# A change to a kernel

A Trainium2 kernel in raw Bass. Each change is traced through the code before it is run; then its result is given, and at the end why.

## The inputs

From the reference program:

~~~python
D_MODEL = 1024
BATCH = 1
SEQ = 512
DEPTH = 1
CHUNK = 64
D_MIX = D_MODEL
HEAD_DIM = 64
D_CONV = D_MIX // 2
D_SPATIAL = D_MIX - D_CONV
N_CONV_GROUPS = D_CONV // HEAD_DIM
N_SP_HEADS = D_SPATIAL // HEAD_DIM
N_MIX_HEADS = N_CONV_GROUPS + N_SP_HEADS
CONV_WIDTH = 3
SP_BLOCK = 128
D_IN = 3 * D_CONV + 2 * D_SPATIAL
N_EXPERTS = 16
N_EXPERT_GROUPS = 4
EXPERTS_PER_GROUP = N_EXPERTS // N_EXPERT_GROUPS
TOP_K = 2
D_EXPERT = D_MODEL // 2
N_ADA = 6
EPS = 1e-6
kernel_name = "hybrid_conv_gmlp_grouped_moe_adaln"
_drawn_inputs = setup_inputs
def setup_inputs(seed: int = 0) -> dict:
    key = jax.random.key(seed)
    ks = jax.random.split(key, 20)
    f32 = jnp.float32
    nrm = lambda k, shape, s: jax.random.normal(k, shape, f32) * s
    return {
        "x": nrm(ks[0], (BATCH, SEQ, D_MODEL), 1.0),
        "c": nrm(ks[1], (BATCH, D_MODEL), 1.0),
        "w_ada": nrm(ks[2], (DEPTH, D_MODEL, N_ADA * D_MODEL), 0.2 * D_MODEL ** -0.5),
        "b_ada": nrm(ks[3], (DEPTH, N_ADA * D_MODEL), 0.02),
        "norm1_g": 1.0 + nrm(ks[4], (DEPTH, D_MODEL), 0.02),
        "norm2_g": 1.0 + nrm(ks[5], (DEPTH, D_MODEL), 0.02),
        "w_in": nrm(ks[6], (DEPTH, D_MODEL, D_IN), D_MODEL ** -0.5),
        "conv_w": nrm(ks[7], (DEPTH, CONV_WIDTH, D_CONV), CONV_WIDTH ** -0.5),
        "conv_b": nrm(ks[8], (DEPTH, D_CONV), 0.02),
        "sp_norm_g": 1.0 + nrm(ks[9], (DEPTH, D_SPATIAL), 0.02),
        "sp_w": nrm(ks[10], (DEPTH, N_SP_HEADS, SP_BLOCK, SP_BLOCK), SP_BLOCK ** -0.5),
        "sp_b": 1.0 + nrm(ks[11], (DEPTH, N_SP_HEADS, SP_BLOCK), 0.02),
        "mix_out_g": 1.0 + nrm(ks[12], (DEPTH, D_MIX), 0.02),
        "w_out": nrm(ks[13], (DEPTH, D_MIX, D_MODEL), D_MIX ** -0.5),
        "router_w": nrm(ks[14], (D_MODEL, N_EXPERTS), D_MODEL ** -0.5),
        "router_b": nrm(ks[15], (N_EXPERTS,), 0.01),
        "exp_w_gate": nrm(ks[16], (DEPTH, N_EXPERTS, D_MODEL, D_EXPERT), D_MODEL ** -0.5),
        "exp_w_up": nrm(ks[17], (DEPTH, N_EXPERTS, D_MODEL, D_EXPERT), D_MODEL ** -0.5),
        "exp_w_down": nrm(ks[18], (DEPTH, N_EXPERTS, D_EXPERT, D_MODEL), D_EXPERT ** -0.5),
        "final_g": 1.0 + nrm(ks[19], (D_MODEL,), 0.02),
    }
def setup_inputs(seed=0):
    import zlib
    import numpy as np
    out = dict(_drawn_inputs(seed))
    spreads = {}
    factors = {'norm1_g': 8.0,
     'norm2_g': 7.048,
     'conv_b': 64.0,
     'sp_norm_g': 8.0,
     'sp_b': 8.0,
     'mix_out_g': 8.0,
     'router_b': 4.941,
     'final_g': 7.967}
    for name, (base, spread) in spreads.items():
        noise = np.random.default_rng([zlib.crc32(name.encode()), seed]).standard_normal(out[name].shape)
        drawn = base * np.exp(spread * noise) if base else spread * noise
        out[name] = __import__('jax').numpy.asarray(drawn.astype(out[name].dtype))
    for name, factor in factors.items():
        out[name] = (out[name] * factor).astype(out[name].dtype)
    return out
~~~

## The kernel

This version passes the check below. Parts that the changes do not touch are left out, as marked.

~~~python
from contextlib import ExitStack
import concourse.bass as bass
from concourse import mybir
ALU = mybir.AluOpType
ACT = mybir.ActivationFunctionType
F32 = mybir.dt.float32
F32R = mybir.dt.float32r
F16 = mybir.dt.float16
I32 = mybir.dt.int32
AX = mybir.AxisListType
P = 128
BANK = 512
EPS = 1e-6
BIG = 1e30
def trunk_kernel(nc, x, c, w_ada, b_ada, norm1_g, norm2_g, w_in, conv_w, conv_b, sp_norm_g, sp_w,
                 sp_b, mix_out_g, w_out, router_w, router_b, exp_w_gate, exp_w_up, exp_w_down,
                 final_g, out):
    _, SEQ, D = x.shape
    E = router_w.shape[1]
    F = exp_w_gate.shape[3]
    T = SEQ // P
    CAP_TILES = SEQ // P
    K = D // P
# ... lines 24 to 29 left out
    G = 4
# ... lines 31 to 40 left out
    FIRST_MOE_PIECE = 28
# ... lines 42 to 51 left out
    KB = 1024
    RING_AT = BASE
    SPLIT_AT = RING_AT + RING * UNIT * 4
    X_AT = SPLIT_AT + SLOTS * 2 * PIECE * 4
    HT_AT = X_AT + T * D * 4
    A_AT = HT_AT + 32 * KB
    B_AT, C_AT = A_AT + 8 * KB, A_AT + 16 * KB
    S_AT = A_AT + 24 * KB
    CONST_AT = S_AT + 6 * KB
    def at(name, offset, shape, dt):
        return nc.alloc_sbuf_tensor_at(name, shape, dt, offset=offset)
# ... lines 63 to 65 left out
    xs = at("xs", X_AT, [P, T, D], F32)
# ... lines 67 to 78 left out
    conv_std = at("conv_std", B_AT + 4 * KB, [P, SEQ], F32)
    conv_r = at("conv_r", B_AT + 6 * KB, [P, SEQ], F32)
    ones_row = at("ones_row", B_AT, [P, P], F32)
    g2_b = at("g2_b", C_AT, [P, D], F32)
    g1_b = at("g1_b", C_AT + 4 * KB, [P, D], F32)
    scale2_b = at("scale2_b", A_AT, [P, D], F32)
    shift2_b = at("shift2_b", A_AT + 4 * KB, [P, D], F32)
    h2_tok = at("h2_tok", B_AT, [P, 2, D], F32)
    wsT = at("wsT", S_AT, [P, H, P], F32)
    spg_b = at("spg_b", S_AT + 4 * KB, [P, DS], F32)
    ada1 = at("ada1", S_AT, [P, BANK], F32)
    ada2 = at("ada2", S_AT + 2 * KB, [P, BANK], F32)
    n2_row = at("n2_row", S_AT + 4 * KB, [P, BANK], F32)
    diag2 = at("diag2", S_AT, [P, T, P], F32)
    comb = at("comb", S_AT + 2 * KB, [P, T * E], F32)
    h2T = at("h2T", HT_AT, [P, K, SEQ], F32)
    xT_hi = at("xT_hi", HT_AT + 16 * KB, [P, K, P], F32R)
# ... lines 96 to 107 stand in the diff
        t = at(name, late[0], [parts, cols], dt)
        late[0] += -(-cols * (2 if dt == F16 else 4) // 32) * 32
        return t
    rankm = keep_late("rankm", T * E, F32)
    w_tok = keep_late("w_tok", 2 * T, F32)
    row_of = keep_late("row_of", 2 * T, I32)
    tok_of = keep_late("tok_of", E, I32)
    tok_now = keep_late("tok_now", 2, I32)
    slot_iota = keep_late("slot_iota", P, F32)
    tok_id = keep_late("tok_id", T, F16)
    over = keep_late("over", 64, I32)
    low_tri = keep_late("low_tri", P, F16)
    ones16 = keep_late("ones16", P, F16)
    rb_b = keep_late("rb_b", E, F32)
    mask16 = keep_late("mask16", T * E, F16)
    assert late[0] <= C_AT + 6 * KB
    head_ones4 = at("head_ones4", A_AT + 2 * KB, [P, P], F32)
# ... lines 125 to 142 left out
    ident = keep("ident", P)
# ... lines 144 to 153 left out
    with ExitStack() as ctx:
        bank = ctx.enter_context(nc.psum_tensor("bank", [P, 8, BANK], F32))
        def sem(name):
            return ctx.enter_context(nc.semaphore(name))
        h2_dram = nc.dram_tensor("h2_dram", [SEQ, D], F32).ap()
        y_dram = nc.dram_tensor("y_dram", [E * P, D], F32).ap()
        landed = [sem(f"unit_landed{s}") for s in range(RING)]
        x_in = [sem(f"x_in{t}") for t in range(T)]
        vec_in, ws_in, spg_in, n2_in, rw_in, rb_in, fin_in = map(sem, (
            "vectors_in", "w_s_in", "sp_gain_in", "norm2_row_in", "router_w_in", "router_b_in", "final_gain_in"))
        ada_b_in = [sem(f"ada_bias_in{q}") for q in range(3)]
        hi_ready, lo_pool, lo_dve, piece_used, ada_used = map(sem, (
            "hi_ready", "lo_by_pool", "lo_by_dve", "piece_used", "ada_unit_used"))
        step, pool_step = sem("dve_step"), sem("pool_step")
        consts, s_eps, s_ho, s_hones, s_expT, s_expand, s_ones, s_late = map(sem, (
            "identity_ready", "eps_ready", "head_ones_set", "head_ones_ready", "expand_turned", "expand_ready",
            "ones_row_ready", "late_constants"))
        s_vT, s_vcols, s_silu_c, s_ws_masked, s_wsT, s_wsT_sb = map(sem, (
# ... lines 172 to 178 stand in the diff
            "gelu_done", "v_squares", "v_rms", "v_normed", "c_ready", "v_mixed", "sp_gated"))
        s_z, s_spsq, s_spred, s_spstd, s_spn = map(sem, ("ch_ready", "sp_squares", "sp_sums", "sp_rms", "sp_normed"))
        s_y, s_ysq, s_nsum, s_nstd, s_rc, s_exp = map(sem, (
            "conv_y_ready", "conv_squares", "conv_sums", "conv_rms", "conv_r_ready", "conv_r_spread"))
        s_spT, s_sphi, s_yT = map(sem, ("sp_turned", "sp_hi_ready", "y_split"))
        s_adaq, s_bc, s_bcev, s_cols2, s_mod2 = map(sem, (
            "ada_rows_ready", "row_spread", "row_kept", "columns2_turned", "mod2_ready"))
        s_x1, s_sq2, s_std2, s_diag2, s_x2T, s_h2T, s_lgT, s_lgTs, s_lg, s_exp2 = map(sem, (
            "x1_ready", "x1_squares", "x1_rms", "diag2_ready", "x1_turned", "h2T_ready", "logits_done", "logits_kept",
            "logits_turned", "router_exp"))
        s_h2a, s_h2b = sem("h2_scaled"), sem("h2_shifted")
        s_h2st = [sem("h2_stored0"), sem("h2_stored1")]
        s_mask, s_rank, s_oh, s_idx, s_tok, s_route = map(sem, (
            "mask_ready", "rank_done", "onehot_ready", "tokens_found", "tok_of_ready", "routing_done"))
        gathered = [sem("tokens_gathered0"), sem("tokens_gathered1")]
        s_xrTh, s_xThi, s_xTlo, s_silu, s_act, s_fT, s_fThi, s_fTlo, s_yev = map(sem, (
            "tokens_turned", "xT_hi_ready", "xT_lo_ready", "silu_done", "act_ready", "act_turned", "fT_hi_ready",
            "fT_lo_ready", "outputs_kept"))
        ov_in, ov_h2_in, ov_pe, ov_dve, ov_silu, ov_over = map(sem, (
            "overflow_weights_in", "overflow_tokens_in", "overflow_pe", "overflow_dve", "overflow_silu", "overflow_over"))
        y_stored = [sem("outputs_stored0"), sem("outputs_stored1")]
        s_back = [sem(f"outputs_back{t}") for t in range(T)]
        s_t1, s_t2, s_sq3, s_t3, s_r3, s_t4, out_st = map(sem, (
            "x1_y1_added", "x2_ready", "x2_squares", "x2_rms", "x2_r_ready", "out_ready", "out_stored"))
        def rt(n):
# ... lines 204 to 210 stand in the diff
            if b < 3:
                eng.wait_ge(s_chunk, 3 * n + b + 1)
            else:
                eng.wait_ge(piece_used, 4 * n + 4)
# ... lines 215 to 219 left out
        def ada_third(u):
            return next((q for q in range(3) if ada_units[q] <= u < ada_units[q] + K), None)
        def chunk_unit(p):
            return chunk_units[p // 4] + (p % 4) // 2
        def moe_piece(h, n):
            return FIRST_MOE_PIECE + 8 + STEP_PIECES * h + n
# ... lines 226 to 232 left out
        def overflow(eng, tile, skip, before=None, expert=None):
            eng.wait_ge(s_route, 1)
# ... lines 235 to 252 left out
        def _(sp):
            def freed(u):
# ... lines 255 to 260 left out
                else:
                    n = 2 * (u - FIRST_MOE_UNIT) + 2
                    sp.wait_ge(lo_pool, FIRST_MOE_PIECE + pool_count(n))
# ... lines 264 to 308 left out
            def load_step(i, h, store=True):
                for n in range(STEP_UNITS):
                    sp.wait_ge(piece_used, i * (2 * STEP_PIECES) + (moe_piece(h, 2 * n + 1) + 1))
# ... lines 312 to 339 left out
            sp.dma_start(fin_b[:], final_g.rearrange("(a d) -> a d", a=1).broadcast_to([P, D])).then_inc(fin_in, 16)
# ... lines 341 to 345 left out
        def _(pool):
            nc.gpsimd.memset(ident[:], 0.0).then_inc(pool_step, 1)
            pool.wait_ge(pool_step, 1)
            nc.gpsimd.affine_select(out=ident[:], in_=ident[:], compare_op=ALU.not_equal, fill=1.0,
                                    base=0, pattern=[[-1, P]], channel_multiplier=1).then_inc(consts, 1)
            nc.gpsimd.memset(ada0[:], 0.0).then_inc(s_zeroed, 1)
# ... lines 352 to 355 left out
            def gather(e, parity, count, before=None):
                nc.gpsimd.tensor_copy(tok_now[:, parity:parity + 1], tok_of[:, bass.ds(e, 1)]).then_inc(pool_step, 1)
# ... lines 358 to 363 left out
            for p in range(FIRST_MOE_PIECE):
                if p == 14:
                    pool.wait_ge(s_mixed, 4)
                    nc.gpsimd.memset(ada1[:], 0.0).then_inc(s_zeroed, 1)
                    nc.gpsimd.memset(ada2[:], 0.0).then_inc(s_zeroed, 1)
                low(p, p + 1)
            pool.wait_ge(s_x1, 2 * T)
            nc.gpsimd.iota(slot_iota[:], pattern=[[1, P]], base=0, channel_multiplier=0,
                           allow_small_or_imprecise_dtypes=True).then_inc(s_late, 1)
            nc.gpsimd.iota(tok_id[:], pattern=[[P, T]], base=0, channel_multiplier=1,
                           allow_small_or_imprecise_dtypes=True).then_inc(s_late, 1)
            nc.gpsimd.memset(ones16[:], 1.0).then_inc(s_late, 1)
            pool.wait_ge(s_late, 3)
            nc.gpsimd.affine_select(out=low_tri[:], in_=ones16[:], compare_op=ALU.is_gt, fill=0.0,
                                    base=0, pattern=[[1, P]], channel_multiplier=-1).then_inc(s_late, 1)
            for t in range(T):
                pool.wait_ge(s_h2a, t + 1)
                nc.gpsimd.tensor_tensor(h2_tok[:, t % 2, :], h2_tok[:, t % 2, :], shift2_b[:], ALU.add).then_inc(s_h2b, 1)
                pool.wait_ge(s_h2b, t + 1)
                pool.dma_start(h2_dram[t * P:(t + 1) * P, :], h2_tok[:, t % 2, :]).then_inc(s_h2st[t % 2], 16)
# ... lines 384 to 394 stand in the diff
                def low_of(n):
                    low(moe_piece(h, n), i * 24 + (moe_piece(h, n) + 1))
                if fetch:
# ... lines 398 to 413 left out
            pool.wait_ge(s_route, 1)
# ... lines 415 to 422 left out
        def _(act_e):
# ... lines 424 to 428 left out
            for t in range(T):
                act_e.dma_start(xs[:, t, :], x[0, t * P:(t + 1) * P, :]).then_inc(x_in[t], 16)
            act_e.dma_start(spg_b[:], sp_norm_g.broadcast_to([P, DS])).then_inc(spg_in, 16)
            act_e.wait_ge(s_vcols, 1)
            nc.scalar.activation(vcols[:, 0:K], vcols[:, 0:K], ACT.Silu).then_inc(s_silu_c, 1)
            act_e.wait_ge(s_eps, 1)
            for t in range(T):
                act_e.wait_ge(x_in[t], 16)
                nc.scalar.activation(square1[:], xs[:, t, :], ACT.Square, accum_out=ss1[:, t:t + 1]).then_inc(s_sq1, 1)
                act_e.wait_ge(s_sq1, t + 1)
            nc.scalar.activation(ss1, ss1, ACT.Sqrt, bias=epsc, scale=1.0 / D).then_inc(s_std1, 1)
            def high(p, u, i=0):
                if p % 2 == 0:
                    act_e.wait_ge(landed[u % RING], i * 16 + 16 * (u // RING + 1))
                if not (isinstance(i, int) and p < SLOTS):
                    act_e.wait_ge(piece_used, i * 24 + (p - SLOTS + 1))
# ... lines 445 to 448 left out
            act_e.wait_ge(s_zeroed, 1)
# ... lines 450 to 477 left out
            act_e.wait_ge(s_zeroed, 3)
# ... lines 479 to 483 left out
            for t in range(T):
                nc.scalar.activation(bank[:, 4 + t, :], u_tok[:, t, :], ACT.Square).then_inc(s_spsq, 1)
# ... lines 486 to 489 left out
            for t in range(CT):
                act_e.wait_ge(s_y, t + 1)
                nc.scalar.activation(y_sq[:, t, :], y_conv[:, t, :], ACT.Square).then_inc(s_ysq, 1)
# ... lines 493 to 500 left out
            for n, dst in enumerate((g1_b, scale2_b, g2_b, shift2_b)):
# ... lines 502 to 504 left out
                                         ACT.Copy).then_inc(s_bcev, 1)
                if n == 1:
                    high1(24)
# ... lines 508 to 525 stand in the diff
                high1(p)
            act_e.wait_ge(s_lg, 1)
            nc.scalar.activation(rt(0), bank[:, 1, 0:T * E], ACT.Exp, scale=-1.0).then_inc(s_exp2, 1)
            high1(31)
# ... lines 530 to 536 left out
            def silu(parity, count):
                act_e.wait_ge(piece_used, count)
# ... lines 539 to 569 left out
            for t in range(T):
                act_e.wait_ge(s_t2, t + 1)
                nc.scalar.activation(out_sb[:, t, :], xs[:, t, :], ACT.Square, accum_out=ss1[:, t:t + 1]).then_inc(s_sq3, 1)
# ... lines 573 to 575 left out
        def _(dve):
            v = nc.vector
            chain = [0]
            def link(ins):
                chain[0] += 1
                ins.then_inc(step, 1)
                dve.wait_ge(step, chain[0])
# ... lines 583 to 592 left out
            v.tensor_scalar(vcols[:, ADA_COL + K:NV], vcols[:, ADA_COL + K:NV], 1.0, None, ALU.add).then_inc(s_vcols, 1)
# ... lines 594 to 602 left out
            dve.wait_ge(consts, 1)
            for t in range(T):
                v.tensor_scalar(diag1[:, t, :], ident[:], r1[:, t:t + 1], None, ALU.mult).then_inc(s_diag1, 1)
            dve.wait_ge(ada_used, 8)
            dve.wait_ge(s_zeroed, 1)
# ... lines 608 to 612 left out
            v.tensor_tensor(mod1[:].rearrange("p (r j) -> p r j", r=4), turned_rows(4),
                            vcols[:, ADA_COL:NV].rearrange("p (r j) -> p r j", r=4), ALU.add).then_inc(s_mod1, 1)
            dve.wait_ge(s_mod1, 1)
            v.tensor_tensor(mod1[:, 8:16], mod1[:, 8:16], vcols[:, N1_COL:N1_COL + 8], ALU.mult).then_inc(s_mod1, 1)
# ... lines 617 to 627 left out
            for t in range(T):
                v.scalar_tensor_tensor(out=v_tok[:, t, :], in0=v_tok[:, t, :], scalar=rv[:, t:t + 1], in1=spg_b[:],
                                       op0=ALU.mult, op1=ALU.mult).then_inc(s_vn, 1)
            dve.wait_ge(s_gelu, 2 * T)
            for h in range(H):
# ... lines 633 to 635 left out
                v.scalar_tensor_tensor(out=u_h, in0=s_h, scalar=vcols[:, SPB_COL + h:SPB_COL + h + 1], in1=u_h,
                                       op0=ALU.add, op1=ALU.mult).then_inc(s_gated, 1)
            for t in range(T):
                dve.wait_ge(s_spsq, t + 1)
                v.tensor_reduce(ssp[:, t * H:(t + 1) * H], bank[:, 4 + t, :].rearrange("p (h d) -> p h d", h=H),
                                AX.X, ALU.add).then_inc(s_spred, 1)
            dve.wait_ge(s_spstd, 1)
            link(v.reciprocal(rsp, ssp))
            for t in range(T):
                y_h = u_tok[:, t, :].rearrange("p (h d) -> p h d", h=H)
                v.tensor_tensor(y_h, y_h, rsp[:, t * H:(t + 1) * H].rearrange("p (h o) -> p h o", o=1).broadcast_to([P, H, HD]),
                                ALU.mult).then_inc(s_spn, 1)
            dve.wait_ge(ada_b_in[1], 64)
            dve.wait_ge(ada_used, 16)
            for j in range(4):
                r = slice(32 * j, 32 * j + 1)
                v.tensor_tensor(ada1[r, :], ada1[r, :], bank[r, 7, :], ALU.add).then_inc(s_adaq, 1)
            for t in range(CT):
                dve.wait_ge(s_c, t + 1)
                wait_bank(dve, 3, t)
                v.tensor_tensor(z[:, t, :], z[:, t, :], bank[:, t, :], ALU.mult).then_inc(s_z, 1)
# ... lines 657 to 663 left out
            for t in range(CT):
                wait_bank(dve, 4, t)
                v.tensor_tensor(y_conv[:, t, :], y_conv[:, t, :], bank[:, 4 + t, :], ALU.mult).then_inc(s_y, 1)
            for m in range(4):
                dve.wait_ge(s_sphi, m + 1)
                v.scalar_tensor_tensor(out=hT_lo[:, 4 + m, :], in0=bank[:, m, :],
                                       scalar=vcols[:, MIX_COL + 4 + m:MIX_COL + 5 + m],
                                       in1=hT_hi[:, 4 + m, :].bitcast(F32), op0=ALU.mult, op1=ALU.subtract).then_inc(s_yT, 1)
            v.memset(ones_row[:], 1.0).then_inc(s_ones, 1)
            dve.wait_ge(s_nstd, 1)
            v.reciprocal(conv_r[:], conv_std[:]).then_inc(s_rc, 1)
# ... lines 675 to 677 left out
            for j in range(4):
                r = slice(32 * j, 32 * j + 1)
                v.tensor_tensor(ada2[r, :], ada2[r, :], bank[r, 5, :], ALU.add).then_inc(s_adaq, 1)
            dve.wait_ge(s_adaq, 8)
            for j in range(2):
                r = slice(32 * j, 32 * j + 1)
                v.scalar_tensor_tensor(out=ada2[r, :], in0=ada2[r, :], scalar=1.0, in1=n2_row[r, :],
                                       op0=ALU.add, op1=ALU.mult).then_inc(s_adaq, 1)
            for t in range(CT):
                dve.wait_ge(s_exp, t + 1)
                link(v.scalar_tensor_tensor(out=y_conv[:, t, :], in0=y_conv[:, t, :],
                                            scalar=vcols[:, MIX_COL + t:MIX_COL + t + 1], in1=bank[:, t, :],
                                            op0=ALU.mult, op1=ALU.mult))
                link(v.tensor_copy(hT_hi[:, t, :], y_conv[:, t, :]))
                v.tensor_tensor(hT_lo[:, t, :], y_conv[:, t, :], hT_hi[:, t, :].bitcast(F32), ALU.subtract).then_inc(s_yT, 1)
# ... lines 693 to 698 stand in the diff
                cols = slice(half * BANK, (half + 1) * BANK)
                for t in range(T):
                    b = t + 4 * (1 - half)
                    wait_bank(dve, 5 + half, t)
                    link(v.tensor_tensor(bank[:, b, :], bank[:, b, :], g1_b[:, cols], ALU.mult))
                    v.tensor_tensor(xs[:, t, cols], xs[:, t, cols], bank[:, b, :], ALU.add).then_inc(s_x1, 1)
            dve.wait_ge(s_cols2, 2)
            dve.wait_ge(s_bcev, 8)
            for t in range(T):
                dve.wait_ge(s_std2, t + 1)
                link(v.reciprocal(r2[:, t:t + 1], ss2[:, t:t + 1]))
                v.tensor_scalar(diag2[:, t, :], ident[:], r2[:, t:t + 1], None, ALU.mult).then_inc(s_diag2, 1)
            for t in range(T):
                if t >= 2:
# ... lines 713 to 733 stand in the diff
            link(v.tensor_tensor(half_of(9), pair[:, :, :, 0], pair[:, :, :, 1], ALU.max))
            link(v.tensor_tensor(half_of(10), pair[:, :, :, 0], pair[:, :, :, 1], ALU.min))
            def g1(n):
                return routing[:, n, 0:T * G]
# ... lines 738 to 741 left out
            link(v.tensor_tensor(g1(11), g1(11), g1(12), ALU.add))
            def first_highest(values, idx, width, tmp, one):
                m = routing[:, tmp, 0:T]
                mb = m.rearrange("p (t o) -> p t o", o=1).broadcast_to([P, T, width])
                cand = r4(tmp + 1, width)
                link(v.tensor_reduce(m, values, AX.X, ALU.max))
                link(v.tensor_tensor(cand, values, mb, ALU.is_equal))
                link(v.scalar_tensor_tensor(out=cand, in0=cand, scalar=-2.0 * E, in1=idx, op0=ALU.mult, op1=ALU.add))
                link(v.tensor_reduce(m, cand, AX.X, ALU.min))
                link(v.tensor_tensor(one, cand, mb, ALU.is_equal))
            in_group = r4(14, G)
            first_highest(r4(11, G), gidx, G, 15, in_group)
            link(v.tensor_scalar(r4(17, G), in_group, BIG, -BIG, ALU.mult, ALU.add))
            gm = routing[:, 14, 0:T * G].rearrange("p (g o) -> p g o", o=1).broadcast_to([P, T * G, 4])
            gp = routing[:, 17, 0:T * G].rearrange("p (g o) -> p g o", o=1).broadcast_to([P, T * G, 4])
            link(v.tensor_tensor(rt(3).rearrange("p (g o) -> p g o", o=4), rt(2).rearrange("p (g o) -> p g o", o=4), gm, ALU.mult))
            link(v.tensor_tensor(rt(3).rearrange("p (g o) -> p g o", o=4), rt(3).rearrange("p (g o) -> p g o", o=4), gp, ALU.add))
            first_highest(S1, eidx, E, 15, oh1)
            link(v.scalar_tensor_tensor(out=S2, in0=oh1, scalar=-3 * BIG, in1=S1, op0=ALU.mult, op1=ALU.add))
            first_highest(S2, eidx, E, 15, oh2)
# ... lines 762 to 785 stand in the diff
                                ALU.subtract).then_inc(lo_dve, 1)
            def low_static(ns):
# ... lines 788 to 824 stand in the diff
                    v.tensor_tensor(xT_lo[:, 4 * half:4 * half + 4, :], bank_k(4 + half),
                                    xT_hi[:, 4 * half:4 * half + 4, :].bitcast(F32), ALU.subtract).then_inc(s_xTlo, 1)
            def act_low(count):
                dve.wait_ge(s_fThi, count)
                v.tensor_tensor(fT_lo[:], bank_k(4), fT_hi[:].bitcast(F32), ALU.subtract).then_inc(s_fTlo, 1)
            def gated_act(parity, count, used):
                dve.wait_ge(s_silu, count)
                dve.wait_ge(piece_used, used)
                v.tensor_tensor(act[:, parity, :], act[:, parity, :], bank[:, 2 * parity + 1, :], ALU.mult).then_inc(s_act, 1)
            def keep_outputs(parity, used, stored=None):
                if stored is not None:
                    dve.wait_ge(y_stored[parity], stored)
                dve.wait_ge(piece_used, used)
                for half in range(2):
                    cols = slice(half * BANK, (half + 1) * BANK)
                    v.tensor_tensor(y_rows[:, parity, cols], bank[:, 6 + half, :], g2_b[:, cols], ALU.mult).then_inc(s_yev, 1)
# ... lines 841 to 846 stand in the diff
                    low(moe_piece(0, n), moe_piece(0, n) + 1)
            def dve_step_of(i, h, turn=True, keep=True, stored=True):
                def low_of(n):
# ... lines 850 to 883 left out
            def ov_dve_tile(e, j, tile):
# ... lines 885 to 887 left out
                v.tensor_scalar(ov_rank[:], ov_rank[:], -float(P), None, ALU.add).then_inc(ov_dve, 1)
                dve.wait_ge(ov_dve, base + 1)
                for t in range(T):
                    v.tensor_scalar(ov_pick[:, t, :], slot_iota[:], ov_rank[:, t:t + 1], None, ALU.is_equal).then_inc(ov_dve, 1)
# ... lines 892 to 894 left out
                for t in range(T):
                    v.tensor_scalar(ov_pick[:, t, :], ov_pick[:, t, :], ov_comb[:, t:t + 1], None, ALU.mult).then_inc(ov_dve, 1)
                dve.wait_ge(ov_pe, pe_base + 2)
                dve.wait_ge(ov_silu, tile + 1)
                v.tensor_tensor(ov_act[:], ov_act[:], bank[:, 3, :], ALU.mult).then_inc(ov_dve, 1)
# ... lines 900 to 904 left out
                for half in range(2):
                    cols = slice(half * BANK, (half + 1) * BANK)
                    v.tensor_tensor(ov_y[:, cols], bank[:, 6 + half, :], g2_b[:, cols], ALU.mult).then_inc(ov_dve, 1)
                dve.wait_ge(ov_pe, pe_base + 6)
                v.tensor_tensor(xs[:].rearrange("p t (h n) -> p (t h) n", h=2), xs[:].rearrange("p t (h n) -> p (t h) n", h=2),
                                bank[:], ALU.add).then_inc(ov_dve, 1)
            overflow(dve, ov_dve_tile, (ov_dve, OV_TILES * OV_DVE + 2), None, ov_expert)
            v.memset(over_f[0:1, 1:2], 0.0).then_inc(ov_over, 1)
            def finish(t):
                dve.wait_ge(s_t3, t + 1)
                nc.vector.reciprocal(r1[:, t:t + 1], ss1[:, t:t + 1]).then_inc(s_r3, 1)
# ... lines 916 to 918 left out
                nc.vector.scalar_tensor_tensor(out=out_sb[:, t, :], in0=xs[:, t, :], scalar=r1[:, t:t + 1], in1=fin_b[:],
                                               op0=ALU.mult, op1=ALU.mult).then_inc(s_t4, 1)
            for t in range(T):
                dve.wait_ge(s_back[t], 32)
                for c in range(2):
                    v.scalar_tensor_tensor(out=xs[:, t, :], in0=y_back[:, t, c, :], scalar=w_tok[:, c * T + t:c * T + t + 1],
                                           in1=xs[:, t, :], op0=ALU.mult, op1=ALU.add).then_inc(s_t1 if c == 0 else s_t2, 1)
# ... lines 926 to 931 left out
        def _(pe):
            mm = nc.tensor.matmul
            pe.wait_ge(consts, 1)
            pe.wait_ge(vec_in, 16 * 8)
            nc.tensor.transpose(bank[:, 6, 0:NV], vrows[0:NV, :], ident[0:NV, 0:NV]).then_inc(s_vT, 1)
            pe.wait_ge(s_hones, 1)
            nc.tensor.transpose(bank[:, 3, 0:P], head_ones4[:], ident[:]).then_inc(s_expT, 1)
# ... lines 939 to 952 left out
            def turn_x(k, diag):
                for t in range(T):
                    m = mm(bank[:, k, t * P:(t + 1) * P], xs[:, t, k * P:(k + 1) * P], diag[:, t, :], start=True, stop=True)
                return m
            def in_ada0(k):
# ... lines 958 to 963 left out
                if k in (5, 6):
                    pe.wait_ge(s_diag1, T)
                    pe.wait_ge(s_expand, 1)
                    for kk in range(2 * k - 10, 2 * k - 8):
                        turn_x(kk, diag1).then_inc(s_xT, 1)
# ... lines 969 to 986 left out
            def chunk(n, first_bank, by_token, k_order=range(8), between=None):
                for q in range(4):
# ... lines 989 to 1005 left out
                    m.then_inc(piece_used, 1)
# ... lines 1007 to 1009 left out
            pe.wait_ge(s_hT, K)
# ... lines 1011 to 1041 left out
            for t in range(CT):
                mm(bank[:, t, :], expand[32 * t:32 * t + 32, :], conv_r[32 * t:32 * t + 32, :], start=True, stop=True).then_inc(s_exp, 1)
            rows = ((ada1, 0), (ada2, 0), (ada2, 64), (ada1, 64))
            def spread(n):
                src, r = rows[n]
                for half in range(2):
                    q = slice(r + 32 * half, r + 32 * half + 1)
                    mm(bank[:, (2 * n + half) % 4, :], ones_row[q, :], src[q, :], start=True, stop=True).then_inc(s_bc, 1)
# ... lines 1050 to 1062 left out
                    turn_ada(ada1, 0).then_inc(s_cols2, 1)
                    turn_ada(ada2, 1).then_inc(s_cols2, 1)
            pe.wait_ge(s_adaq, 8)
            pe.wait_ge(s_nstd, 1)
# ... lines 1067 to 1086 stand in the diff
                for s in range(t + 1):
                    mm(bank[:, 2, t * E:(t + 1) * E], low_tri[:] if s == t else ones16[:], mask16[:, s * E:(s + 1) * E],
                       start=(s == 0), stop=(s == t))
# ... lines 1090 to 1102 stand in the diff
                    m = nc.tensor.transpose(bank[:, 4 + k // 4, (k % 4) * P:(k % 4 + 1) * P],
                                            x_rows[:, parity, k * P:(k + 1) * P], ident[:])
                    if k == 3:
                        m.then_inc(s_xrTh, 1)
                m.then_inc(s_xrTh, 1)
            def in_proj(h, i, ns, first_bank):
                for q, n in enumerate(ns):
                    p = moe_piece(h, n) if h >= 0 else FIRST_MOE_PIECE + n
# ... lines 1111 to 1115 left out
                    elif on_pool(n):
                        pe.wait_ge(lo_pool, FIRST_MOE_PIECE + pool_count(n + 1))
# ... lines 1118 to 1123 left out
                    m.then_inc(piece_used, 1)
# ... lines 1125 to 1129 left out
            def out_proj(ps, waits):
                for k, p in enumerate(ps):
# ... lines 1132 to 1135 left out
                    m.then_inc(piece_used, 1)
# ... lines 1137 to 1229 left out
~~~

## The check

Each version is built for the chip and then run in the instruction-level simulator with its race detector on. The run must end, and the outputs must be finite and agree with the reference within bounds. A version can fail by a data race, a semaphore race, a deadlock, NaN or inf, wrong values, a read of memory that it has not written, or a refusal by the build. The simulator fills memory that was never written with NaN and refuses most reads of bytes that still belong to an earlier tile.

## Change 1, to the kernel above

~~~diff
--- before.py
+++ after.py
@@ -96,12 +96,15 @@
     xT_lo = at("xT_lo", HT_AT + 20 * KB, [P, K, P], F32R)
     fT_hi = at("fT_hi", HT_AT + 24 * KB, [P, KF, P], F32R)
     fT_lo = at("fT_lo", HT_AT + 26 * KB, [P, KF, P], F32R)
-    rw = at("rw", HT_AT + 28 * KB, [P, K, E], F32)
-    lgT = at("lgT", C_AT + 6 * KB, [E, SEQ], F32)
+    rw = at("rw", S_AT + 4 * KB, [P, K, 32], F32)
+    fold = at("fold", S_AT + 5 * KB, [P, 32], F32)
+    lgT = at("lgT", C_AT + 6 * KB, [P, SEQ], F32)
     act = at("act", HT_AT, [P, 2, F], F32)
     x_rows = at("x_rows", A_AT, [P, 2, D], F32)
     y_rows = at("y_rows", B_AT, [P, 2, D], F32)
+    numbers = at("numbers", HT_AT + 28 * KB, [P, T, E], F32)
     onehot = at("onehot", HT_AT + 12 * KB, [P, 2, T, P], F16)
+    tok_val = at("tok_val", HT_AT + 11 * KB, [P, 2, T * E], F16)
     routing = at("routing", HT_AT + 4 * KB, [P, 28, T * E], F32)
     late = [C_AT + 4 * KB]
     def keep_late(name, cols, dt, parts=P):
@@ -172,7 +175,8 @@
             "vectors_turned", "vectors_ready", "silu_c_ready", "w_s_masked", "w_s_turned", "w_s_ready"))
         s_sq1, s_std1, s_diag1, s_xT, s_ada_row, s_cols, s_mod1 = map(sem, (
             "x_squares", "x_rms", "diag1_ready", "x_turned", "ada0_row_ready", "columns_turned", "mod1_ready"))
-        s_zeroed = sem("ada_zeroed")
+        s_zeroed, s_fold, s_tokval = map(sem, ("ada_zeroed", "router_constants", "token_values_ready"))
+        s_counts = sem("expert_counts_kept")
         s_modded, s_hT = sem("h_modulated"), sem("h_split")
         s_chunk = sem("chunk_bank_done")
         s_gelu, s_vsq, s_vstd, s_vn, s_c, s_mixed, s_gated = map(sem, (
@@ -204,7 +208,7 @@
             return routing[:, n, :]
         def bank_k(b):
             return bank[:, b, :].rearrange("p (k n) -> p k n", n=P)
-        row_f, over_f = routing[:, 23, 0:2 * T], routing[:, 24, :]
+        row_f, over_f, place_f = routing[:, 23, 0:2 * T], routing[:, 24, :], routing[:, 25, 0:2 * T]
         def turned_rows(b):
             return bank[:, b, :].rearrange("p (j r z) -> p r j z", r=4, z=32)[:, :, :, 0]
         def wait_bank(eng, n, b):
@@ -384,11 +388,10 @@
             low(FIRST_MOE_PIECE + 2, FIRST_MOE_PIECE + 3)
             for b in range(2):
                 pool.wait_ge(s_h2st[b], 32)
+            pool.wait_ge(s_tok, 1)
             for e in range(2):
-                pool.wait_ge(s_tok, e + 1)
                 gather(e, e, e)
             low(FIRST_MOE_PIECE + 5, FIRST_MOE_PIECE + 6)
-            pool.wait_ge(s_tok, E)
             pool.wait_ge(s_xrTh, 2)
             gather(2, 0, 2)
             def pool_step_of(i, h, fetch=True):
@@ -508,18 +511,18 @@
                     high1(25)
             high1(26)
             high1(27)
-            act_e.wait_ge(piece_used, FIRST_MOE_PIECE)
-            act_e.dma_start(rw[:], router_w.rearrange("(k p) e -> p k e", p=P)).then_inc(rw_in, 16)
+            act_e.wait_ge(s_fold, 2)
+            act_e.dma_start(rw[:, :, 0:E], router_w.rearrange("(k p) e -> p k e", p=P)).then_inc(rw_in, 16)
             for t in range(T):
                 act_e.wait_ge(s_x1, T + t + 1)
-                nc.scalar.activation(bank[:, 6:8, :].rearrange("p a b -> p (a b)"), xs[:, t, :], ACT.Square,
+                nc.scalar.activation(h2_tok[:, t % 2, :], xs[:, t, :], ACT.Square,
                                      accum_out=ss2[:, t:t + 1]).then_inc(s_sq2, 1)
                 act_e.wait_ge(s_sq2, t + 1)
                 nc.scalar.activation(ss2[:, t:t + 1], ss2[:, t:t + 1], ACT.Sqrt, bias=epsc,
                                      scale=1.0 / D).then_inc(s_std2, 1)
             act_e.dma_start(rb_b[:], router_b.rearrange("(a e) -> a e", a=1).broadcast_to([P, E])).then_inc(rb_in, 16)
-            for k in range(K):
-                act_e.wait_ge(s_x2T, k + 1)
+            for n, k in enumerate((4, 5, 6, 7, 0, 1, 2, 3)):
+                act_e.wait_ge(s_x2T, n + 1)
                 nc.scalar.activation(h2T[:, k, :], bank[:, k, :], ACT.Identity, bias=mod2[:, k:k + 1],
                                      scale=mod2[:, 8 + k:9 + k]).then_inc(s_h2T, 1)
             for p in range(28, 31):
@@ -693,6 +696,9 @@
             dve.wait_ge(s_cols2, 2)
             v.tensor_copy(mod2[:, 0:8].rearrange("p (r j) -> p r j", r=2), turned_rows(0)[:, 2:4, :]).then_inc(s_mod2, 1)
             v.tensor_copy(mod2[:, 8:16].rearrange("p (r j) -> p r j", r=2), turned_rows(1)[:, 0:2, :]).then_inc(s_mod2, 1)
+            v.memset(rw[:], 0.0).then_inc(s_fold, 1)
+            dve.wait_ge(consts, 1)
+            v.tensor_reduce(fold[:], ident[:].rearrange("p (j e) -> p e j", j=4), AX.X, ALU.add).then_inc(s_fold, 1)
             for half in range(2):
                 if half == 0:
                     dve.wait_ge(s_bcev, 2)
@@ -713,21 +719,20 @@
                     dve.wait_ge(s_h2st[t % 2], 16)
                 v.scalar_tensor_tensor(out=h2_tok[:, t % 2, :], in0=xs[:, t, :], scalar=r2[:, t:t + 1], in1=scale2_b[:],
                                        op0=ALU.mult, op1=ALU.mult).then_inc(s_h2a, 1)
+            dve.wait_ge(s_late, 4)
+            eidx, gidx = numbers[:], numbers[:, :, 0:G]
+            link(v.tensor_scalar(eidx, slot_iota[:, 0:E].rearrange("p (o e) -> p o e", o=1).broadcast_to([P, T, E]), 1.0, None, ALU.mult))
             dve.wait_ge(s_lgT, 1)
-            v.tensor_copy(lgT[:], bank[0:E, 0, :]).then_inc(s_lgTs, 1)
+            v.tensor_copy(lgT[:], bank[:, 4, :]).then_inc(s_lgTs, 1)
             def r4(n, m=E):
                 return routing[:, n, 0:T * m].rearrange("p (t e) -> p t e", t=T)
             scores, sel, S1, S2, oh1, oh2, M = r4(1), r4(2), r4(3), r4(4), r4(5), r4(6), r4(7)
-            eidx, gidx, rowbase = r4(20), r4(21, G), r4(22)
+            rowbase = r4(22)
             dve.wait_ge(s_exp2, 1)
             link(v.tensor_scalar(rt(8), rt(0), 1.0, None, ALU.add))
             link(v.reciprocal(rt(1), rt(8)))
             dve.wait_ge(rb_in, 16)
             link(v.tensor_tensor(sel, scores, rb_b[:].rearrange("p (o e) -> p o e", o=1).broadcast_to([P, T, E]), ALU.add))
-            dve.wait_ge(s_late, 4)
-            link(v.tensor_scalar(eidx, slot_iota[:, 0:E].rearrange("p (o e) -> p o e", o=1).broadcast_to([P, T, E]), 1.0, None, ALU.mult))
-            link(v.tensor_scalar(rowbase, eidx, float(P), None, ALU.mult))
-            link(v.tensor_copy(gidx, eidx[:, :, 0:G]))
             pair = rt(2).rearrange("p (g a b) -> p g a b", a=2, b=2)
             def half_of(n):
                 return routing[:, n, 0:2 * T * G].rearrange("p (g a) -> p g a", a=2)
@@ -762,24 +767,20 @@
             link(v.tensor_tensor(M, oh1, oh2, ALU.add))
             v.tensor_copy(mask16[:], rt(7)).then_inc(s_mask, 1)
             for n, one in enumerate((oh1, oh2)):
-                link(v.tensor_tensor(r4(15), one, scores, ALU.mult))
-                link(v.tensor_reduce(routing[:, 18, n * T:(n + 1) * T], r4(15), AX.X, ALU.add))
-            link(v.tensor_tensor(routing[:, 19, 0:T], routing[:, 18, 0:T], routing[:, 18, T:2 * T], ALU.add))
-            link(v.reciprocal(routing[:, 19, T:2 * T], routing[:, 19, 0:T]))
-            for n in range(2):
-                link(v.tensor_tensor(w_tok[:, n * T:(n + 1) * T], routing[:, 18, n * T:(n + 1) * T], routing[:, 19, T:2 * T], ALU.mult))
+                v.tensor_tensor(tok_val[:, n, :].rearrange("p (t e) -> p t e", t=T), one,
+                                tok_id[:].rearrange("p (t o) -> p t o", o=1).broadcast_to([P, T, E]), ALU.mult).then_inc(s_tokval, 1)
             dve.wait_ge(s_rank, 1)
             link(v.scalar_tensor_tensor(out=rt(15), in0=bank[:, 2, 0:T * E], scalar=1.0, in1=rt(7), op0=ALU.add, op1=ALU.mult))
             link(v.tensor_scalar(rankm[:], rt(15), -1.0, None, ALU.add))
-            def onehots(e):
-                if e >= 2:
-                    dve.wait_ge(s_idx, e - 1)
+            v.tensor_copy(over_f[0:1, 16:32], bank[0:1, 2, T * E:T * E + E]).then_inc(s_counts, 1)
+            for n, one in enumerate((oh1, oh2)):
+                link(v.tensor_tensor(r4(15), one, rankm[:].rearrange("p (t e) -> p t e", t=T), ALU.mult))
+                link(v.tensor_reduce(place_f[:, n * T:(n + 1) * T], r4(15), AX.X, ALU.add))
                 for t in range(T):
-                    v.tensor_scalar(onehot[:, e % 2, t, :], slot_iota[:], rankm[:, t * E + e:t * E + e + 1], None,
+                    v.tensor_scalar(onehot[:, n, t, :], slot_iota[:], place_f[:, n * T + t:n * T + t + 1], None,
                                     ALU.is_equal).then_inc(s_oh, 1)
-            def tokens(e):
-                dve.wait_ge(s_idx, e + 1)
-                v.tensor_copy(tok_of[:, e:e + 1], bank[:, 3 + 4 * (e % 2), 0:1]).then_inc(s_tok, 1)
+            dve.wait_ge(s_idx, 1)
+            v.tensor_copy(tok_of[:], bank[:, 3, 0:E]).then_inc(s_tok, 1)
             def low(p, ready):
                 dve.wait_ge(hi_ready, ready)
                 v.tensor_tensor(w_lo[:, p % SLOTS, :], raw_of(p), w_hi[:, p % SLOTS, :].bitcast(F32),
@@ -788,37 +789,7 @@
                 for n in ns:
                     if not on_pool(n):
                         low(FIRST_MOE_PIECE + n, FIRST_MOE_PIECE + n + 1)
-            onehots(0)
-            onehots(1)
-            tokens(0)
-            tokens(1)
             low_static(range(0, 4))
-            for e in range(2, E):
-                onehots(e)
-                tokens(e)
-            for n, one in enumerate((oh1, oh2)):
-                link(v.tensor_tensor(r4(15 + n), one, w_tok[:, n * T:(n + 1) * T].rearrange("p (t o) -> p t o", o=1)
-                                     .broadcast_to([P, T, E]), ALU.mult))
-            link(v.tensor_tensor(comb[:], rt(15), rt(16), ALU.add))
-            link(v.tensor_scalar(rt(17), rankm[:], float(P), None, ALU.is_lt))
-            link(v.tensor_tensor(rt(15), rankm[:], rt(22), ALU.add))
-            link(v.tensor_tensor(rt(15), rt(15), rt(17), ALU.mult))
-            for n, one in enumerate((oh1, oh2)):
-                link(v.tensor_tensor(r4(16), one, r4(15), ALU.mult))
-                link(v.tensor_reduce(row_f[:, n * T:(n + 1) * T], r4(16), AX.X, ALU.add))
-                link(v.tensor_tensor(r4(16), one, r4(17), ALU.mult))
-                link(v.tensor_reduce(routing[:, 18, n * T:(n + 1) * T], r4(16), AX.X, ALU.add))
-                link(v.tensor_tensor(w_tok[:, n * T:(n + 1) * T], w_tok[:, n * T:(n + 1) * T],
-                                     routing[:, 18, n * T:(n + 1) * T], ALU.mult))
-            link(v.tensor_copy(row_of[:], row_f))
-            link(v.tensor_copy(over_f[0:1, 16:32], bank[0:1, 2, T * E:T * E + E]))
-            link(v.tensor_reduce(over_f[0:1, 0:1], over_f[0:1, 16:32], AX.X, ALU.max))
-            link(v.tensor_scalar(over_f[0:1, 0:1], over_f[0:1, 0:1], -float(P), 0.0, ALU.add, ALU.max))
-            link(v.memset(over_f[0:1, 1:16], 0.0))
-            for j in (2, 3):
-                link(v.tensor_scalar(over_f[0:1, 16 * j:16 * j + 16], over_f[0:1, 16:32], -float(P * j), 0.0, ALU.add, ALU.max))
-            link(v.tensor_scalar(over_f[0:1, 16:32], over_f[0:1, 16:32], -float(P), 0.0, ALU.add, ALU.max))
-            v.tensor_copy(over[0:1, :], over_f[0:1, 0:64]).then_inc(s_route, 1)
             def turned_low(count):
                 for half in range(2):
                     dve.wait_ge(s_xThi, count + half)
@@ -841,6 +812,37 @@
             turned_low(1)
             low_static(range(4, 8))
             gated_act(0, 1, FIRST_MOE_PIECE + 8)
+            for n, one in enumerate((oh1, oh2)):
+                link(v.tensor_tensor(r4(15), one, scores, ALU.mult))
+                link(v.tensor_reduce(routing[:, 18, n * T:(n + 1) * T], r4(15), AX.X, ALU.add))
+            link(v.tensor_tensor(routing[:, 19, 0:T], routing[:, 18, 0:T], routing[:, 18, T:2 * T], ALU.add))
+            link(v.reciprocal(routing[:, 19, T:2 * T], routing[:, 19, 0:T]))
+            for n in range(2):
+                link(v.tensor_tensor(w_tok[:, n * T:(n + 1) * T], routing[:, 18, n * T:(n + 1) * T], routing[:, 19, T:2 * T], ALU.mult))
+            for n, one in enumerate((oh1, oh2)):
+                link(v.tensor_tensor(r4(15 + n), one, w_tok[:, n * T:(n + 1) * T].rearrange("p (t o) -> p t o", o=1)
+                                     .broadcast_to([P, T, E]), ALU.mult))
+            link(v.tensor_tensor(comb[:], rt(15), rt(16), ALU.add))
+            link(v.tensor_scalar(rowbase, eidx, float(P), None, ALU.mult))
+            link(v.tensor_scalar(rt(17), rankm[:], float(P), None, ALU.is_lt))
+            link(v.tensor_tensor(rt(15), rankm[:], rt(22), ALU.add))
+            link(v.tensor_tensor(rt(15), rt(15), rt(17), ALU.mult))
+            for n, one in enumerate((oh1, oh2)):
+                link(v.tensor_tensor(r4(16), one, r4(15), ALU.mult))
+                link(v.tensor_reduce(row_f[:, n * T:(n + 1) * T], r4(16), AX.X, ALU.add))
+                link(v.tensor_tensor(r4(16), one, r4(17), ALU.mult))
+                link(v.tensor_reduce(routing[:, 18, n * T:(n + 1) * T], r4(16), AX.X, ALU.add))
+                link(v.tensor_tensor(w_tok[:, n * T:(n + 1) * T], w_tok[:, n * T:(n + 1) * T],
+                                     routing[:, 18, n * T:(n + 1) * T], ALU.mult))
+            link(v.tensor_copy(row_of[:], row_f))
+            dve.wait_ge(s_counts, 1)
+            link(v.tensor_reduce(over_f[0:1, 0:1], over_f[0:1, 16:32], AX.X, ALU.max))
+            link(v.tensor_scalar(over_f[0:1, 0:1], over_f[0:1, 0:1], -float(P), 0.0, ALU.add, ALU.max))
+            link(v.memset(over_f[0:1, 1:16], 0.0))
+            for j in (2, 3):
+                link(v.tensor_scalar(over_f[0:1, 16 * j:16 * j + 16], over_f[0:1, 16:32], -float(P * j), 0.0, ALU.add, ALU.max))
+            link(v.tensor_scalar(over_f[0:1, 16:32], over_f[0:1, 16:32], -float(P), 0.0, ALU.add, ALU.max))
+            v.tensor_copy(over[0:1, :], over_f[0:1, 0:64]).then_inc(s_route, 1)
             turned_low(3)
             for n in range(4):
                 if not on_pool(n):
@@ -1067,20 +1069,28 @@
             chunk(5, 4, True, [4, 5, 6, 7, 0, 1, 2, 3], in_o0)
             pe.wait_ge(s_mod2, 2)
             chunk(6, 0, True, [4, 5, 6, 7, 0, 1, 2, 3])
+            def turn_tile(t, ks, **inc):
+                for k in ks:
+                    m = mm(bank[:, k, t * P:(t + 1) * P], xs[:, t, k * P:(k + 1) * P], diag2[:, t, :], start=True, stop=True)
+                    if t == T - 1:
+                        m.then_inc(s_x2T, 1)
+            for t in range(T - 1):
+                pe.wait_ge(s_diag2, t + 1)
+                turn_tile(t, range(4, 8))
             pe.wait_ge(s_x1, 2 * T)
-            pe.wait_ge(s_sq2, T)
+            for t in range(T - 1):
+                turn_tile(t, range(0, 4))
             pe.wait_ge(s_diag2, T)
-            for k in range(K):
-                turn_x(k, diag2).then_inc(s_x2T, 1)
+            turn_tile(T - 1, (4, 5, 6, 7, 0, 1, 2, 3))
             pe.wait_ge(rw_in, 16)
-            for k in range(K):
-                pe.wait_ge(s_h2T, k + 1)
-                m = mm(bank[0:E, 0, :], rw[:, k, :], h2T[:, k, :], start=(k == 0), stop=(k == K - 1))
+            for n, k in enumerate((4, 5, 6, 7, 0, 1, 2, 3)):
+                pe.wait_ge(s_h2T, n + 1)
+                m = mm(bank[32 * (k % 4):32 * (k % 4) + 32, 4, :], rw[:, k, :], h2T[:, k, :], start=(n < 4), stop=(n >= 4))
             m.then_inc(s_lgT, 1)
             pe.wait_ge(s_lgTs, 1)
-            pe.wait_ge(s_h2T, 2)
-            for t in range(T):
-                m = nc.tensor.transpose(bank[:, 1, t * E:(t + 1) * E], lgT[:, t * P:(t + 1) * P], ident[0:E, 0:E])
+            pe.wait_ge(s_h2T, K)
+            for t in range(T):
+                m = mm(bank[:, 1, t * E:(t + 1) * E], lgT[:, t * P:(t + 1) * P], fold[:, 0:E], start=True, stop=True)
             m.then_inc(s_lg, 1)
             pe.wait_ge(s_mask, 1)
             for t in range(T):
@@ -1090,13 +1100,12 @@
             for s in range(T):
                 m = mm(bank[:, 2, T * E:T * E + E], ones16[:], mask16[:, s * E:(s + 1) * E], start=(s == 0), stop=(s == T - 1))
             m.then_inc(s_rank, 1)
-            for e in range(E):
-                pe.wait_ge(s_oh, 4 * e + 4)
-                if e >= 2:
-                    pe.wait_ge(s_tok, e - 1)
-                for t in range(T):
-                    m = mm(bank[:, 3 + 4 * (e % 2), 0:1], onehot[:, e % 2, t, :], tok_id[:, t:t + 1], start=(t == 0), stop=(t == T - 1))
-                m.then_inc(s_idx, 1)
+            pe.wait_ge(s_tokval, 2)
+            for n in range(2 * T):
+                pe.wait_ge(s_oh, n + 1)
+                c, t = divmod(n, T)
+                m = mm(bank[:, 3, 0:E], onehot[:, c, t, :], tok_val[:, c, t * E:(t + 1) * E], start=(n == 0), stop=(n == 2 * T - 1))
+            m.then_inc(s_idx, 1)
             def turn_rows(parity, count):
                 pe.wait_ge(gathered[parity], count)
                 for k in range(K):
~~~

### Trace

1. The hunks, in order.
 - Layout: `rw` moves to S_AT+4K and widens to [P,8,32] (1024 bytes). New `fold` is at S_AT+5K (128 bytes), `numbers` at HT_AT+28K (256 bytes), `tok_val` at HT_AT+11K (256 bytes, F16). `lgT` takes 128 partitions.
 - Semaphores: `s_fold`, `s_tokval` and `s_counts` are new.
 - `place_f` is routing row 25.
 - Pool: one wait `s_tok` 1 replaces the counts up to E.
 - ACT: `rw` DMA after `s_fold` 2; Square goes to `h2_tok` instead of banks 6:8; h2T order is 4..7, 0..3.
 - DVE: memset of `rw` and reduction into `fold`; `numbers` built early; bank 4 copied to `lgT`; `tok_val`, counts and eight onehots; weight and row arithmetic moved behind `gated_act(0, ...)`.
 - PE: x1 turned tile by tile; logits in four quadrants of bank 4; fold matmul to bank 1; one token matmul group in bank 3.

2. Is `rw` written over live bytes? S_AT+4K held `spg_b` and then `n2_row`. The last printed read of `n2_row` is DVE's `in1=n2_row[r, :]`, followed on DVE by the linked y_conv operations and then by `v.memset(rw[:], 0.0)`. The Trainium skill's PSUM page calls the VectorE queue strict FIFO, and the step waits lie in between. `fold` ends at S_AT+5K+128, below CONST_AT = S_AT+6K. Closed.

3. Are all bytes of `rw` and `fold` written before PE reads them? The memset covers 32 columns and the reduction writes 32; each increments `s_fold`. ACT waits for 2, then loads columns 0:16, and PE waits `rw_in` 16. That chain orders memset, DMA and matmul, so columns 16..31 are zero. `fold[p,e]` sums ident[p,32j+e] over j, which is 1 exactly where p mod 32 = e.

4. Does Square race in `h2_tok`? Slot 0 covers `ones_row`; slot 1 covers `conv_std` and `conv_r`. ACT waits `s_x1` T+t+1. DVE reached that after `s_exp`, so `conv_r` reads are over. The `ones_row` matmuls are read back by ACT's own eight `s_bcev` copies, whose waits are left out; DVE had also waited `s_bcev` 2 only before x1. The copies read the results of the spreads and precede Square on ACT, so the spreads must be over if that read-back is ordered at all. Tile 2 rewrites slot 0 after `s_sq2` 1 and 2. DVE's diag loop waits `s_std2` 1..4 before its first `h2_tok` write. Closed on the printed lines.

5. Can early turning hit banks 4..7 while DVE still uses them, or read unfinished xs? For t=0 PE waits `s_diag2` 1, which needs `s_std2` 1, which needs `s_x1` 5: half 0 of all tiles (banks 4..7) and half 1 of tile 0 are finished. For t=2 the count is 7, so xs[:,2,512:1024] is final. Banks 0..3 are entered only after `s_x1` 8. ACT no longer writes banks 6:8, so dropping PE's `s_sq2` wait leaves no PSUM writer. Tile 3 comes last with banks 4,5,6,7,0,1,2,3, giving `s_x2T` 1..8 in exactly ACT's order.

6. Logits. n=0 (k=4) waits `s_h2T` 1, so ACT has read bank 4 before PE overwrites it in quadrant 0. n=1..3 start quadrants 1..3 of bank 4. n=4 (k=0) adds to quadrant 0; n=7 (k=3) to quadrant 3. Does a later start erase an earlier sum? The Trainium skill's PSUM page gives the zero region as bank × quadrants written, so each start touches its own 32 partitions. The output starts 0/32/64/96 are the legal column tiles, and these are column tiles with full rows, not different row tiles. Matmuls complete in order, so the last increment covers all eight.

7. DVE copies all 128 partitions of bank 4 after `s_lgT`. All are written, rows 16..31 of a quadrant as zero. `lgT` is 2048 bytes, ending at C_AT+8K = S_AT. The fold matmul contracts 128 partitions: out[tok,e] is the sum of the four quadrants' logits, into bank 1 after `s_h2T` 8. The four writes use separate columns and nothing accumulates across them. Values are right.

8. `numbers`: DVE waits `s_late` 4 earlier than before. Pool emits those after `s_x1` 8 and before its `s_h2a` loop; DVE's tiles 2 and 3 already needed Pool's stores, so no cycle arises. HT_AT+28K lies beyond `fT_lo` (26K + 2K) and beyond h2T (16K). `eidx` is linked, and gidx is a view of columns 0:4.

9. `tok_val` covers h2T k=5 bytes; DVE waited `s_lgT`, so those reads ended. Routing ends at 4K + 28·256 = 11K, so the two do not touch, and 11K+256 is below `onehot` at 12K, which ends at 14K. Token ids to 511 are exact in F16. `tok_id` comes from `s_late`.

10. Placement. `rankm` is linked. For n=0, the product and the reduction into `place_f` columns 0..3 are linked, then four onehots follow; n=1 gives columns 4..7. PE n=0 waits `s_oh` 1 (c=0, t=0), n=5 waits 6 (c=1, t=1), n=7 waits 8. out[slot,e] sums onehot[tok,slot]·tok_val[tok,e]: each token lands once per choice at its rank, and ranks ≥128 match no slot. Empty slots give 0. Start on n=0 only, stop on n=7: one group in bank 3. The two halves of `onehot` (4 tiles each) are never reused. This is what 16 separate groups gave.

11. Are the counts still in bank 2 when copied? The copy now follows `s_rank` and precedes the onehots. PE's later bank use follows the gather, which needs `s_tok`, which needs DVE past this copy. The later `dve.wait_ge(s_counts, 1)` orders the reduction. Row 24 has no printed writer in between.

12. Semaphore counts: `s_tok` now reaches only 1, `s_idx` 1, `s_oh` 8. The printed waits are `s_tok` 1, `s_idx` 1 and `s_oh` n+1, all met. Any wait in omitted lines cannot be seen. Pool gathers experts 0 and 1 after one complete `tok_of`, so nothing is half-written.

13. Moving `s_route` behind `gated_act(0, 1, FIRST_MOE_PIECE + 8)`: does anything needed by that call wait for it? It needs `s_silu` 1 and expert 0's pieces, from gather 0 and weights. The printed waiters are `overflow` and Pool's wait after its step definitions, both late. No cycle shows.

14. Do the moved computations meet reused bytes? `act` occupies HT 0..4K, routing 4..11K, xT and fT 16..28K, `numbers` 28K on; `comb` is over ada2, whose reads ended at `s_bcev` 8 and `s_cols2` 2. Rows 1, 5 and 6 keep scores and choices; row 22 is linked before row 15 uses it. Links are counted in trace order, so the chain stays consistent.

15. No printed fault survives. The riskiest access is the bank 4 reuse for logits while ACT still drains other banks; `pe.wait_ge(s_h2T, n + 1)` with the same 4,5,6,7,0,1,2,3 order closes it. The remaining doubt lies in omitted waits on `s_route`. The forecast is a pass.

Verdict before the run: it passes the check (chance of passing: 83 in 100).

### Result

The version passed the check.

## Why change 1 passed

A near version failed with a data race:

~~~text
RaceCondition: Single-core race (core 0)
WRITE(routing_93) without proper synchronization with prior op READ(h2T_80) which is PE instruction #895, but this WRITE is only synchronized with PE instructions through #862.
Prior Instruction I-3148 :  PE Matmult wait:S[h2T_ready]>=1 out=[dt.float32@bank_set+2048:[[4096, 32], [1, 512]]] in=[dt.float32@h2T_80_set+2048:[[4096, 128], [1, 512]], dt.float32@rw_85_set+128:[[256, 128], [1, 32]]] start_tensor_calc=True stop_tensor_calc=False tile_size=(128, 32) tile_position=(0, 0) 
[cut]
~~~

From that version to this one:

~~~diff
--- before.py
+++ after.py
@@ -103,4 +103,5 @@
     x_rows = at("x_rows", A_AT, [P, 2, D], F32)
     y_rows = at("y_rows", B_AT, [P, 2, D], F32)
+    numbers = at("numbers", HT_AT + 28 * KB, [P, T, E], F32)
     onehot = at("onehot", HT_AT + 12 * KB, [P, 2, T, P], F16)
     tok_val = at("tok_val", HT_AT + 11 * KB, [P, 2, T * E], F16)
@@ -720,7 +721,6 @@
                                        op0=ALU.mult, op1=ALU.mult).then_inc(s_h2a, 1)
             dve.wait_ge(s_late, 4)
-            eidx, gidx = (routing[:, n, 0:T * m].rearrange("p (t e) -> p t e", t=T) for n, m in ((20, E), (21, G)))
+            eidx, gidx = numbers[:], numbers[:, :, 0:G]
             link(v.tensor_scalar(eidx, slot_iota[:, 0:E].rearrange("p (o e) -> p o e", o=1).broadcast_to([P, T, E]), 1.0, None, ALU.mult))
-            link(v.tensor_copy(gidx, eidx[:, :, 0:G]))
             dve.wait_ge(s_lgT, 1)
             v.tensor_copy(lgT[:], bank[:, 4, :]).then_inc(s_lgTs, 1)
~~~

The change pulls the write of `eidx` ahead of `dve.wait_ge(s_lgT, 1)`, to just after `dve.wait_ge(s_late, 4)`. At that point PE may still be reading `h2T` for the logits. `h2T` starts at HT_AT and takes 8·512·4 bytes, 16 KiB, while `routing` runs from 4 KiB to 11 KiB inside it. Row 20 of `routing` would begin at 4K + 20·256 = 9 KiB, inside the k=4 slice (8 to 10 KiB).

The line that keeps it right is `numbers = at("numbers", HT_AT + 28 * KB, [P, T, E], F32)`: it lies past `h2T`, in the bytes that the old `rw` held, and `rw` has moved to S_AT + 4 KiB.

The near version kept `eidx` and `gidx` in rows 20 and 21 of `routing`. Its message names a WRITE to `routing_93` against a READ of `h2T_80` by a matmul waiting `h2T_ready` >= 1, which is the k=4 logits matmul. The message does not print the writing instruction; it is likely the `tensor_scalar` into `eidx`. The rule comes from the code and the message: an overlapping write needs a wait that covers the last PE read, and here `s_lgT` is the first that does so.

On a chip. No chip run of this version is shown, and a pass in the simulator leaves that open.

The trace in hindsight. The forecast was right. Step 8 decided it: it places `numbers` beyond `h2T` (16K) and beyond `fT_lo` (26K + 2K). It does not say that the write now precedes `dve.wait_ge(s_lgT, 1)`, which is what makes the address matter. Step 15 misplaces the riskiest access at "bank 4 reuse for logits"; the near version's race is on `h2T` bytes.

Step 9 holds: k=5 spans 10 to 12 KiB, so `tok_val` at 11 KiB lies inside it, and the wait on `s_lgT` that the step names comes before the write.



Steps 4, 12 and 13 rested partly on left-out lines (the `s_bcev` copies, unseen waits, waiters on `s_route`); the pass settles those for the simulator only.

To carry over. When a write to a buffer aliased at fixed offsets is moved ahead of a wait, compute its byte range against every buffer whose reads that wait had covered, and check that the new home is free by then.
